# A change to a kernel

A Trainium2 kernel in raw Bass. Each change is traced through the code before it is run; then its result is given, and at the end why.

## The inputs

From the reference program:

~~~python
D_MODEL = 1024
BATCH = 1
SEQ = 512
DEPTH = 1
D_MIX = 2 * D_MODEL
D_POOL = D_MIX // 2
D_MLSTM = D_MIX - D_POOL
POOL_WINDOWS = (2, 4, 8, 16)
N_POOL_GROUPS = len(POOL_WINDOWS)
POOL_GROUP_DIM = D_POOL // N_POOL_GROUPS
N_HEADS = 4
HEAD_DIM = D_MLSTM // N_HEADS
QKV_BLOCK = 4
N_QKV_BLOCKS = D_MLSTM // QKV_BLOCK
CONV_WIDTH = 5
CHUNK = 128
N_DIRS = 2
EPS = 1e-6
NEG_INF = -1e30
DEPTH_2 = 2
N_MIXERS = 2
HEAD_DIM_2 = 64
ROPE_THETA = 10000.0
NORM_EPS = 1e-6
NSA_HEADS = 16
NSA_KV_HEADS = 4
CMP_LEN = 32
CMP_STRIDE = 16
CMP_HIDDEN = 256
SLC_LEN = 64
SLC_TOPK = 16
WIN_LEN = 512
FORCE_BONUS = 1e4
SLC_Q_CHUNK = 16
NSA_IN_DIM = NSA_HEADS * HEAD_DIM_2 + 6 * NSA_KV_HEADS * HEAD_DIM_2 + 3 * NSA_HEADS
SWA_HEADS = 16
SWA_KV_HEADS = 2
SWA_WINDOW = 128
SWA_IN_DIM = SWA_HEADS * HEAD_DIM_2 + 2 * SWA_KV_HEADS * HEAD_DIM_2
Q_BLOCK = 128
D_FF = 2816
CONV_WIDTH_2 = 3
N_A = (DEPTH_2 + 1) // 2
N_B = DEPTH_2 // 2
_drawn_inputs = setup_inputs
def setup_inputs(seed=0):
    out = dict(first_inputs(seed))
    for name, value in second_inputs(seed + 1).items():
        if name != "x":
            out[name + "_2"] = value
    return out
def setup_inputs(seed=0):
    import zlib
    import numpy as np
    out = dict(_drawn_inputs(seed))
    spreads = {}
    factors = {'conv_b': 3.187,
     'nsa_cmp_pe_2': 6.799,
     'nsa_gate_b_2': 3.787,
     'swa_b_qkv_2': 2.982,
     'swa_sinks_2': 59.28,
     'swa_b_o_2': 23.921,
     'ffn_conv_b_2': 3.977,
     'norm_mix_2': 6.056,
     'norm_ffn_2': 2.712,
     'norm_final_2': 7.768}
    for name, (base, spread) in spreads.items():
        noise = np.random.default_rng([zlib.crc32(name.encode()), seed]).standard_normal(out[name].shape)
        drawn = base * np.exp(spread * noise) if base else spread * noise
        out[name] = __import__('jax').numpy.asarray(drawn.astype(out[name].dtype))
    for name, factor in factors.items():
        out[name] = (out[name] * factor).astype(out[name].dtype)
    return out
~~~

## The kernel

This version passes the check below. Parts that the changes do not touch are left out, as marked.

~~~python
from contextlib import ExitStack
import numpy as np
import concourse.bass as bass
from concourse import mybir
F32 = mybir.dt.float32
F32R = mybir.dt.float32r
BF16 = mybir.dt.bfloat16
ALU = mybir.AluOpType
ACT = mybir.ActivationFunctionType
AX = mybir.AxisListType
P = 128
S = 512
NT = S // P
D = 1024
KT = D // P
EPS = 1e-6
# ... lines 17 to 22 left out
HQ = 16
DH = 64
NG = 4
CMP = 31
CP = 32
# ... lines 28 to 35 left out
W0, T0, _w, _t = {}, {}, 0, 0
for _name, _n in STAGES:
    W0[_name], T0[_name] = _w, _t
# ... lines 39 to 43 left out
X0, _x = {}, 0
for _name, _n in XST:
    X0[_name] = _x
    _x += _n
COLS, _c = {}, 0
# ... lines 49 to 52 left out
    COLS[_name] = _c
    _c += _n
NCOL = _c
# ... lines 56 to 59 left out
class Steps:
    def __init__(self, eng, sem):
        self.eng, self.sem, self.n, self.off = eng, sem, 0, 0
    def mark(self, ins):
        ins.then_inc(self.sem, 1)
        self.n += 1
        return self.n
    def wait(self, n=None):
        self.eng.wait_ge(self.sem, self.off + (self.n if n is None else n))
def build(nc, a):
    with ExitStack() as ctx:
        def sb(name, shape, dt=F32):
            return ctx.enter_context(nc.sbuf_tensor("sb_" + name, shape, dt))
        def sem(name):
            return ctx.enter_context(nc.semaphore(name))
        R = sb("resid", [P, KT, S])
        XH = sb("x_hi", [P, KT, S], F32R)
        XL = sb("x_lo", [P, KT, S], F32R)
# ... lines 78 to 80 left out
        cols = sb("cols", [P, NCOL])
        rows = sb("rows", [P, NROW])
        ident = sb("ident", [P, P])
        ones = sb("ones", [P, P])
# ... lines 85 to 87 left out
        rstd = sb("rstd", [P, S])
        small = sb("small", [P, 160])
        PS = ctx.enter_context(nc.psum_tensor("ps", [P, 8, S], F32))
        NA = 30712
        arena = sb("arena", [P, NA])
        def col(name, k=0):
            return cols[:, COLS[name] + k:COLS[name] + k + 1]
        def carve(at, *shape):
            n = int(np.prod(shape))
            v = arena[:, at:at + n]
            if len(shape) == 2:
                v = v.rearrange("p (a b) -> p a b", b=shape[1])
            if len(shape) == 3:
                v = v.rearrange("p (a b c) -> p a b c", b=shape[1], c=shape[2])
            if len(shape) == 4:
                v = v.rearrange("p (a b c d) -> p a b c d", b=shape[1], c=shape[2], d=shape[3])
            return v
# ... lines 105 to 124 left out
        ACOL = carve(o_nm + S, 8, DH)
# ... lines 126 to 132 left out
        SQ, RMS = carve(0, 2, S), carve(1024, S)
# ... lines 134 to 139 left out
        VS, VW = carve(o + 10240, NT, NG, 65), carve(o + 11280, NT, NG, 65)
        VN = 96
        v_rows = [arena[:, o + 10240 + 1040 * m:o + 10240 + 1040 * (m + 1) + VN - 65] for m in range(2)]
        v_pad = arena[:, o + 12320:o + 12352]
        o1 = o + 12352
        CW1 = [carve(o1 + 4096 * i, 16, 2 * P) for i in range(2)]
        OA = carve(o1, NT, 8, 2, DH)
        XB = [carve(o1 + 8192 + 2048 * i, 16, NG, CP) for i in range(2)]
        PE_ = carve(o1 + 8192, 2, 2, S)
        PT_ = carve(o1 + 10240, 2, 2, S)
        o2 = o1 + 12288
        CW2 = carve(o2, 2, 2, P)
        HID = [carve(o2 + 512 + 256 * i, 2, NG, CP) for i in range(2)]
# ... lines 153 to 158 stand in the diff
        PTC = [carve(o1 + 10240 + 512 * i, 4, P) for i in range(2)]
        assert o2 + 4416 <= NA
        MID = carve(o, FT, S)
        AP_ = carve(o + 11264, 2, S + 2)
# ... lines 163 to 166 left out
        nmx = small[:, 4:12].rearrange("p (a b) -> p a b", b=2)
        nmr = small[:, 12:20].rearrange("p (a b) -> p a b", b=2)
        esk = small[:, 20:28].rearrange("p (a b) -> p a b", b=2)
        ske = small[:, 28:36].rearrange("p (a b) -> p a b", b=2)
        rec = small[:, 36:44].rearrange("p (a b) -> p a b", b=2)
# ... lines 172 to 177 stand in the diff
        dn = sb("dn", [P, 4])
        consts_in = sem("consts_in")
        x_in = [sem(f"x_in{k}") for k in range(KT)]
        cols_in = sem("cols_in")
        raw_in = [sem(f"raw_in{i}") for i in range(RAW)]
        zero_set = sem("zero_set")
        hi_made = sem("hi_made")
        tile_split = sem("tile_split")
# ... lines 186 to 192 stand in the diff
        normed = sem("normed")
        down_added = sem("down_added")
        bd_ready = sem("bd_ready")
        pool_in = sem("pool_in")
        conv_ready, c_ready, mz_raw, mz_ready = sem("conv_ready"), sem("c_ready"), sem("mz_raw"), sem("mz_ready")
        pooled_ready, sz_ready, pool_mm, yp_ready = sem("pooled_ready"), sem("sz_ready"), sem("pool_mm"), sem("yp_ready")
        q_mm, q_out, vt_mm, vt_out, gate_mm, g16 = (sem(x) for x in ("q_mm", "q_out", "vt_mm", "vt_out", "gate_mm", "g16"))
        g_placed, f_rest, nm_ready, fm_ready, emt_ready, cols_mm, acol_ready = (
            sem(x) for x in ("g_placed", "f_rest", "nm_ready", "fm_ready", "emt_ready", "cols_mm", "acol_ready"))
        a_ready = sem("a_ready")
        m_bc, s_mm1, wd_ready, w_exp, p_ready, num_mm, num_out = (
            sem(x) for x in ("m_bc", "s_mm1", "wd_ready", "w_exp", "p_ready", "num_mm", "num_out"))
        var_ready, hstd, xhat, yt_mm, skip_ready, ym_ready = (
            sem(x) for x in ("var_ready", "hstd", "xhat", "yt_mm", "skip_ready", "ym_ready"))
        rope_in, kv_ready = sem("rope_in"), sem("kv_ready")
        tok_t, tok_out = sem("tok_t"), sem("tok_out")
        gt_raw, gt_ready = sem("gt_raw"), sem("gt_ready")
        xb_ready, hid_mm, hid_ready, cmp_mm, cmp_ready = (
            sem(x) for x in ("xb_ready", "hid_mm", "hid_ready", "cmp_mm", "cmp_ready"))
        cs_mm, cs_arg, cs_exp, cs_norm, cs_t, cs_tout, cs_o, cs_out = (
            sem(x) for x in ("cs_mm", "cs_arg", "cs_exp", "cs_norm", "cs_t", "cs_tout", "cs_o", "cs_out"))
        s_mm, nmax, p_exp, pt_mm, pt_d, pt_a, o_mm, o_done = (
            sem(x) for x in ("s_mm", "nmax", "p_exp", "pt_mm", "pt_d", "pt_a", "o_mm", "o_done"))
        oa_mm = sem("oa_mm")
        qb_raw, qb_ready = sem("qb_raw"), sem("qb_ready")
        ff_conv, ff_silu, mid_ready, down_mm = sem("ff_conv"), sem("ff_silu"), sem("mid_ready"), sem("down_mm")
        out_ready, out_done = sem("out_ready"), sem("out_done")
        block = ctx.enter_context(nc.Block())
        def psum(bank, n=S):
            return PS[:, bank, 0:n]
# ... lines 223 to 225 left out
        def _(sp):
            for k in range(KT):
                sp.dma_start(R[:, k, :], a["x"][:, k, :]).then_inc(x_in[k], 16)
# ... lines 229 to 240 left out
            for k in range(KT):
                sp.wait_ge(normed, KT + k + 1)
                sp.dma_start(a["out"][:, k, :], R[:, k, :]).then_inc(out_done, 16)
            sp.wait_ge(out_done, 16 * KT)
        @block.gpsimd
        def _(pool):
            def split(it, s, first=False):
                pool.wait_ge(raw_in[s], 16 * (it + 1))
                if not first:
                    pool.wait_ge(tile_used, 4 * it + (s - SPL + 1))
                nc.gpsimd.tensor_tensor(WH[:, s % SPL], raw[:, s], zero.unsqueeze(2).broadcast_to([P, KT, P]), ALU.add
                                        ).then_inc(hi_made, 1)
                pool.wait_ge(hi_made, 4 * it + (s + 1))
                nc.gpsimd.tensor_tensor(WL[:, s % SPL], raw[:, s], WH[:, s % SPL].bitcast(F32),
# ... lines 255 to 261 stand in the diff
                for s in range(RAW):
                    split(it, s)
            for s in range(NW % RAW):
                split(NW // RAW, s)
        @block.scalar
        def _(act):
            step = Steps(act, act_step)
            act.dma_start(cols[:], a["cols"]).then_inc(cols_in, 16)
            def constants():
                for dst, name in ((wqkv, "wqkv"), (bdm, "bdm"), (poolw, "pool_w"),
                                  (invc, "invc"), (wg, "wg"), (ident[:], "ident"), (rows[:], "rows"),
# ... lines 273 to 297 stand in the diff
            for j in range(KT):
                act.wait_ge(freed, 16 + j + 1)
                nc.scalar.activation(SZ[:, j], SZ[:, j], ACT.Silu).then_inc(sz_ready, 1)
            for j in range(KT):
                act.wait_ge(freed, 24 + j + 1)
                nc.scalar.activation(MZ[:, j], MZ[:, j], ACT.Silu).then_inc(mz_ready, 1)
            act.wait_ge(tile_used, W0["wo_pool"])
            for k in range(KT):
                act.wait_ge(yp_ready, k + 1)
                nc.scalar.copy(XH[:, k], SZ[:, k]).then_inc(xh_ready, 1)
            act.wait_ge(xl_ready, X0["wo_pool"] + KT)
# ... lines 309 to 323 left out
            step.wait()
            step.mark(nc.scalar.activation(t[64:128], t[64:128], ACT.Exp, scale=-1.0))
            step.wait()
            nc.scalar.activation(t[64:128], t[64:128], ACT.Ln, bias=1.0).then_inc(f_rest, 1)
            act.wait_ge(fm_ready, 1)
            nc.scalar.activation(gr[5][0:64], gr[4][0:64], ACT.Exp, scale=-1.0).then_inc(emt_ready, 1)
            act.wait_ge(acol_ready, 1)
            for h in range(HEADS):
                act.wait_ge(wd_ready, 2 * (h + 1))
                for j in range(NT):
                    for d in range(2):
# ... lines 335 to 337 left out
                        bias = ACOL[:, j, 32 * d + h:32 * d + h + 1]
# ... lines 339 to 341 left out
                        if others[1] > others[0]:
                            nc.scalar.activation(w[:, rest:rest + others[1] - others[0]],
                                                 PS[:, 6 + d, others[0]:others[1]], ACT.Exp, bias=bias)
                        nc.scalar.activation(w[:, dg:dg + P], WD[:, d, j], ACT.Exp, bias=bias).then_inc(w_exp, 1)
            for j in range(KT):
                nc.scalar.mul(C[:, j], C[:, j], col("skip", j)).then_inc(skip_ready, 1)
            act.wait_ge(var_ready, 1)
            nc.scalar.activation(rv[:], rv[:], ACT.Sqrt).then_inc(hstd, 1)
            act.wait_ge(tile_used, W0["wo_m"])
            for k in range(KT):
                act.wait_ge(ym_ready, k + 1)
                nc.scalar.copy(XH[:, k], MZ[:, k]).then_inc(xh_ready, 1)
# ... lines 354 to 361 stand in the diff
                                     ACT.Gelu_apprx_tanh).then_inc(hid_ready, 1)
            act.wait_ge(gt_raw, 1)
            nc.scalar.activation(GT, GT, ACT.Sigmoid).then_inc(gt_ready, 1)
            def c_exp(i):
# ... lines 366 to 400 left out
            def attention(units, v0, swa):
                def exps(v):
# ... lines 403 to 409 left out
                    nc.scalar.activation(PE_[:, v % 2, 0, 0:n], PS[:, 2 + 2 * (v % 2), 0:n], ACT.Exp,
                                         bias=nmr[:, v % 4, 0:1])
                    nc.scalar.activation(PE_[:, v % 2, 1, 0:n], PS[:, 3 + 2 * (v % 2), 0:n], ACT.Exp,
                                         bias=nmr[:, v % 4, 1:2]).then_inc(p_exp, 1)
# ... lines 414 to 425 left out
            def attention_out(stage, n0):
                act.wait_ge(tile_used, W0[stage])
                for c in range(KT):
                    act.wait_ge(oa_mm, n0 + c + 1)
                    nc.scalar.copy(XH[:, c], psum(2 + c % 2)).then_inc(xh_ready, 1)
            def ffn(layer):
# ... lines 432 to 435 left out
                x0, w0, wd = X0[f"down{layer}"], W0[f"gu{layer}"], W0[f"down{layer}"]
                for f in range(FT):
                    if f < 4:
                        act.wait_ge(tile_used, wd)
                    else:
                        act.wait_ge(tile_used, wd + f - 3)
                    act.wait_ge(mid_ready, layer * FT + f + 1)
# ... lines 443 to 455 stand in the diff
                bias = col("b_k") if j == 0 else col("b_q", j - 1) if j < 9 else col("b_v")
                nc.scalar.activation(b, b, ACT.Identity, bias=bias).then_inc(qb_ready, 1)
            act.wait_ge(tok_t, 6)
# ... lines 459 to 482 stand in the diff
                return (T0[stage] + j) % 2
# ... lines 484 to 490 stand in the diff
                        ins = nc.vector.scalar_tensor_tensor(R[:, k], psum(b), col(bias, k), R[:, k], ALU.add, ALU.add)
# ... lines 492 to 503 stand in the diff
                    BD[n], wqkv[:, n].unsqueeze(2).broadcast_to([P, KT, 32, 4]),
                    bdm.unsqueeze(1).unsqueeze(3).broadcast_to([P, KT, 32, 4]), ALU.mult))
            for dst, src in ((identb[:], ident[:]), (masks[:], masks32), (cmask[:], cmask32)):
# ... lines 507 to 511 left out
            step.wait()
            for j in range(KT):
                b = product("in", j)
                nc.vector.tensor_tensor(U[:, j, UPAD:UPAD + S], psum(b), rstd[:], ALU.mult).then_inc(freed, 1)
                dve.wait_ge(freed, j + 1)
                step.mark(nc.vector.tensor_scalar(C[:, j], U[:, j, 0:S], col("conv_w", j), col("conv_b", j), ALU.mult, ALU.add))
                for t in range(1, TAPS):
                    step.wait()
# ... lines 520 to 525 left out
            for j in range(KT):
# ... lines 527 to 532 left out
                nc.vector.tensor_tensor(x[:, 8:8 + S], psum(b), rstd[:], ALU.mult).then_inc(freed, 1)
                dve.wait_ge(freed, 8 + j + 1)
                src, dst, width, sh = x, s0, 536, 1
                while sh < w:
                    width -= sh
                    step.mark(nc.vector.tensor_tensor(dst[:, 0:width], src[:, 0:width], src[:, sh:sh + width], ALU.add))
                    step.wait()
                    src, dst, sh = dst, (s1 if dst is s0 else s0), 2 * sh
                step.mark(nc.vector.tensor_tensor(dst[:, 0:S], src[:, 8 - left:8 - left + S], invc[:, j // 2], ALU.mult))
                step.wait()
                nc.vector.tensor_tensor(pooled[:, j], dst[:, 0:S], x[:, 8:8 + S], ALU.subtract).then_inc(pooled_ready, 1)
            for j in range(KT):
                b = product("in", 16 + j)
                nc.vector.tensor_tensor(SZ[:, j], psum(b), rstd[:], ALU.mult).then_inc(freed, 1)
            dve.wait_ge(pooled_ready, KT)
            for j in range(KT):
                b = product("in", 24 + j)
                nc.vector.tensor_tensor(MZ[:, j], psum(b), rstd[:], ALU.mult).then_inc(freed, 1)
# ... lines 551 to 567 left out
            step.wait()
            step.mark(nc.vector.tensor_tensor_scan(F[0:32], one5[64:96], lf[64:96], 0.0, ALU.mult, ALU.add))
            step.mark(nc.vector.tensor_tensor_scan(F[32:64, ::-1], one5[96:128, ::-1], lf[96:128, ::-1], 0.0, ALU.mult, ALU.add))
            step.wait()
            nc.vector.tensor_tensor(A[0:64], PS[0:64, 6, :], F[0:64], ALU.subtract).then_inc(a_ready, 1)
# ... lines 573 to 576 left out
            step.wait()
            nc.vector.tensor_scalar(NM[0:64], M[0:64], -1.0, None, ALU.mult).then_inc(nm_ready, 1)
            nc.vector.tensor_tensor(FM[0:64], F[0:64], M[0:64], ALU.add).then_inc(fm_ready, 1)
# ... lines 580 to 584 left out
            def weights(h):
                for d in range(2):
                    dve.wait_ge(m_bc, 2 * h + d + 1)
                    nc.vector.tensor_tensor(WD[:, d], psum(6 + d).rearrange("p (j t) -> p j t", j=NT),
                                            masks[:, d].unsqueeze(1).broadcast_to([P, NT, P]), ALU.add).then_inc(wd_ready, 1)
# ... lines 590 to 600 left out
            def head_out(h):
                for i in range(NT):
                    for d in range(2):
# ... lines 604 to 608 left out
                        step.wait()
                        step.mark(nc.vector.tensor_tensor(dn[:, 1:2], PS[:, b, 256:257], dn[:, 0:1], ALU.max))
                        step.wait()
                        step.mark(nc.vector.reciprocal(dn[:, 2:3], dn[:, 1:2]))
                        step.wait()
# ... lines 614 to 621 left out
                    step.wait()
                    step.mark(nc.vector.bn_aggr(mv[:, 4 * h + i], bn6))
                    step.wait()
# ... lines 625 to 630 left out
            nc.vector.tensor_scalar(rv[:], mv[:, :, 1], EPS, None, ALU.add).then_inc(var_ready, 1)
            dve.wait_ge(hstd, 1)
            step.mark(nc.vector.reciprocal(rv[:], rv[:]))
            step.wait()
            for h in range(HEADS):
                for i in range(NT):
                    hh = H[:, i, HD * h:HD * (h + 1)]
                    nc.vector.tensor_scalar(hh, hh, mv[:, 4 * h + i, 0:1], rv[:, 4 * h + i:4 * h + i + 1],
                                            ALU.subtract, ALU.mult).then_inc(xhat, 1)
            for j in range(KT):
                dve.wait_ge(yt_mm, j + 1)
                dve.wait_ge(skip_ready, j + 1)
                dve.wait_ge(mz_ready, j + 1)
                step.mark(nc.vector.scalar_tensor_tensor(C[:, j], psum(2 + j % 2), col("mh", j), C[:, j], ALU.mult, ALU.add))
                step.wait()
# ... lines 646 to 667 stand in the diff
                if ropes[0]:
                    dve.wait_ge(rope_in, ropes[0])
                ropes[0] += 1
                step.mark(nc.vector.stream_shuffle(TS, src, swap))
                ins = nc.vector.scalar_tensor_tensor(TM, src, scale, c_, ALU.mult, ALU.mult)
# ... lines 673 to 676 left out
                step.wait()
                step.mark(nc.vector.scalar_tensor_tensor(TS, TS, scale, s_, ALU.mult, ALU.mult))
                step.wait()
                if signal is not None:
                    dve.wait_ge(signal, first)
                nc.vector.tensor_tensor(out, TM, TS, ALU.add).then_inc(rope_in, 1)
            def compression_input(kv, src):
                pe0 = COLS["pe_k" if kv == 0 else "pe_v"]
                for g in range(NG):
# ... lines 686 to 688 left out
                    for par in range(2):
                        for mh in range(2):
                            ins = nc.vector.tensor_tensor(
                                XB[kv][DH * par:DH * par + DH, 8 * mh:8 * mh + 8, g, 0:CMP],
                                tok[:, par, :, mh:mh + CMP],
                                pe[:, par, 8 * mh:8 * mh + 8].unsqueeze(2).broadcast_to([DH, 8, CMP]), ALU.add)
                            ins.then_inc(xb_ready, 1)
            t0 = T0["nsa"]
            for j, out in ((0, KC[:, 0]), (1, KC[:, 1])):
                rotary(psum(product("nsa", j)), csr, snr, out, 1.0, freed, t0 + j + 1)
            for j in range(2):
                nc.vector.tensor_tensor(VC[:, j], psum(product("nsa", 2 + j)), rstd[:], ALU.mult).then_inc(freed, 1)
            for n, out in enumerate((KS[:, 0], KS[:, 1], KW[:, 0], KW[:, 1])):
                rotary(psum(product("nsa", 4 + n)), csr, snr, out, 1.0, freed, t0 + 5 + n)
            dve.wait_ge(rope_in, 6)
# ... lines 704 to 712 stand in the diff
                if j >= 2:
                    dve.wait_ge(tok_t, j - 1)
                nc.vector.tensor_tensor((TS, TM)[j % 2], psum(b), rstd[:], ALU.mult).then_inc(freed, 1)
            def c_arg(i):
# ... lines 717 to 720 left out
                step.wait()
# ... lines 722 to 724 left out
                step.wait()
                step.mark(nc.vector.tensor_scalar(cst[:, 0], cst[:, 0], 1e20, None, ALU.min))
                step.wait()
# ... lines 728 to 737 left out
            def c_norm(i):
                dve.wait_ge(cs_exp, i + 1)
                step.mark(nc.vector.tensor_reduce(cst[:, 1], SX[i % 2], AX.X, ALU.add))
                step.wait()
                step.mark(nc.vector.tensor_scalar(cst[:, 1], cst[:, 1], 1e-30, None, ALU.max))
                step.wait()
                step.mark(nc.vector.reciprocal(cst[:, 2], cst[:, 1]))
                step.wait()
# ... lines 746 to 748 left out
                step.wait()
# ... lines 750 to 769 left out
            nc.vector.tensor_tensor(GT, psum(7).rearrange("p (t x) -> p t x", x=P)[:, :, 0:48],
                                    rows[:, 0:48].unsqueeze(1).broadcast_to([P, NT, 48]), ALU.add).then_inc(gt_raw, 1)
# ... lines 772 to 783 left out
            def attention(units, v0, swa):
                def maxima(v):
# ... lines 786 to 794 left out
                    step.wait()
# ... lines 796 to 798 left out
                    nc.vector.tensor_tensor(ske[:, v % 4], nmr[:, v % 4], nsk.rearrange("p (a b) -> p a b", a=2)[:, :, c],
                                            ALU.subtract).then_inc(qb_raw, 1)
# ... lines 801 to 807 left out
                def output(v):
# ... lines 809 to 811 left out
                    if swa:
                        dve.wait_ge(p_exp, v + 1)
                        step.mark(nc.vector.tensor_tensor(rec[:, 2], o_[:, :, DH], esk[:, v % 4], ALU.add))
                        step.wait()
# ... lines 816 to 818 left out
                    step.wait()
                    w = rec[:, 0]
                    if not swa:
                        g = GT[:, i].rearrange("p (g x) -> p g x", x=12)[:, 2 * (c // 4):2 * (c // 4) + 2, 3 * (c % 4) + 1 + m]
                        step.mark(nc.vector.tensor_tensor(rec[:, 1], rec[:, 0], g, ALU.mult))
                        step.wait()
# ... lines 825 to 846 left out
            def attention_out(stage, n0):
                for c in range(KT):
                    dve.wait_ge(oa_mm, n0 + c + 1)
                    lo(stage, c, psum(2 + c % 2))
            def ffn(layer):
# ... lines 852 to 855 left out
                step.wait()
                before = step.n
                with dve.Fori(0, FT // 2) as it:
                    step.off = 4 * it
                    for b in range(2):
                        w = [fcw[:, bass.ds(t * FT + b + 2 * it, 1)] for t in range(3)]
                        bias = fcb[:, bass.ds(b + 2 * it, 1)]
                        bank = (t0 + 2 * b) % 2
                        dve.wait_ge(tile_used, W0[st] + 4 * it + (2 * b + 1))
                        nc.vector.tensor_tensor(AP_[:, b, 2:2 + S], psum(bank), rstd[:], ALU.mult).then_inc(freed, 1)
                        dve.wait_ge(freed, t0 + 4 * it + (2 * b + 1))
                        step.mark(nc.vector.tensor_scalar(CV[:, b], AP_[:, b, 0:S], w[0], bias, ALU.mult, ALU.add))
                        step.wait()
                        step.mark(nc.vector.scalar_tensor_tensor(CV[:, b], AP_[:, b, 1:1 + S], w[1], CV[:, b], ALU.mult, ALU.add))
                        step.wait()
                        nc.vector.scalar_tensor_tensor(CV[:, b], AP_[:, b, 2:2 + S], w[2], CV[:, b], ALU.mult, ALU.add
                                                       ).then_inc(ff_conv, 1)
                        dve.wait_ge(tile_used, W0[st] + 4 * it + (2 * b + 2))
                        nc.vector.tensor_tensor(TU[:, b], psum(1 - bank), rstd[:], ALU.mult).then_inc(freed, 1)
                        dve.wait_ge(freed, t0 + 4 * it + (2 * b + 2))
# ... lines 876 to 879 left out
                for f in range(FT):
                    dve.wait_ge(xh_ready, X0[f"down{layer}"] + f + 1)
                    nc.vector.tensor_tensor(XL[:, f % 4], MID[:, f], XH[:, f % 4].bitcast(F32), ALU.subtract).then_inc(xl_ready, 1)
                for k in range(KT):
                    if k < KT - 1:
                        dve.wait_ge(down_mm, (KT - 1) * layer + k + 1)
                    else:
                        dve.wait_ge(tile_used, W0[f"down{layer}"] + FT)
# ... lines 888 to 897 stand in the diff
            t0 = T0["swa"]
            for j in range(10):
                b = product("swa", j)
                if j >= 2:
                    dve.wait_ge(rope_in, 14 + j - 1)
                nc.vector.tensor_tensor(TB[:, j % 2], psum(b), rstd[:], ALU.mult).then_inc(freed, 1)
                if j >= 1:
                    dve.wait_ge(qb_ready, j)
                    rotary(TB[:, (j - 1) % 2], cs, sn, KS[:, 0] if j == 1 else QN[:, j - 2],
# ... lines 907 to 926 stand in the diff
            def channel_major(stage, j, n, xname=None):
                w, t = W0[stage] + j, T0[stage] + j
                x = X0[xname or stage]
                wait_bank(t)
                pe.wait_ge(tile_split, w + 1)
                s = w % SPL
                for k in range(KT):
                    if j == 0:
                        pe.wait_ge(xh_ready, x + k + 1)
                        pe.wait_ge(xl_ready, x + k + 1)
                    out = psum(t % 2)
                    mm(out, WH[:, s, k], XH[:, k], start=(k == 0), stop=False)
                    mm(out, WH[:, s, k], XL[:, k], start=False, stop=False)
                    ins = mm(out, WL[:, s, k], XH[:, k], start=False, stop=(k == KT - 1))
                ins.then_inc(tile_used, 1)
            def linear(stage, n=KT, q=None):
# ... lines 943 to 949 stand in the diff
                    pe.wait_ge(tok_out, bank_free - 1)
                for i in range(NT):
                    ins = nc.tensor.transpose(PS[:, 7, P * i:P * (i + 1)], src[:, P * i:P * (i + 1)], ident[:])
                ins.then_inc(tok_t, 1)
            def head_scores(h):
                for j in range(NT):
                    if h >= 1:
                        pe.wait_ge(p_ready, 8 * (h - 1) + 2 * j + 2)
                    for e in range(2):
                        ins = mm(psum(2 + j), K1[:, 2 * h + e, P * j:P * (j + 1)], Q1[:, 2 * h + e], start=(e == 0), stop=(e == 1))
# ... lines 960 to 972 left out
            for j in range(KT + 1):
                if j < KT:
                    pe.wait_ge(c_ready, j + 1)
                    for n, src in enumerate((C[:, j], C[:, j], U[:, j, UPAD:UPAD + S])):
                        if j >= 1:
                            pe.wait_ge(q_out, 3 * (j - 1) + n + 1)
                        mm(psum(2 + n), BD[n][:, j].rearrange("p a b -> p (a b)"), src, start=True, stop=True).then_inc(q_mm, 1)
# ... lines 980 to 992 left out
            mm(psum(6), place_w[0:16], G16[0:16], start=True, stop=True).then_inc(g_placed, 1)
# ... lines 994 to 1031 left out
            for h in range(HEADS):
# ... lines 1033 to 1039 left out
                pe.wait_ge(freed, T0["wo_pool"] + POOL_TILES[h][-1] + 1)
                numerators(h)
            pe.wait_ge(xhat, 16)
            for j in range(KT):
                if j >= 2:
                    pe.wait_ge(ym_ready, j - 1)
                for i in range(NT):
# ... lines 1047 to 1053 stand in the diff
            for kv in range(2):
                for ht in range(2):
                    for m in range(16):
                        ins = mm(PS[:, 2 + kv, P * ht:P * (ht + 1)], CW1[kv][:, m, P * ht:P * (ht + 1)],
                                 XB[kv][:, m].rearrange("p g c -> p (g c)"), start=(m == 0), stop=(m == 15))
                ins.then_inc(hid_mm, 1)
            channel_major("nsa", 16, 21)
            pe.wait_ge(hid_ready, 2)
            for ht in range(2):
                ins = mm(PS[:, 4, 0:P], CW2[:, 0, ht], HID[0][:, ht].rearrange("p g c -> p (g c)"), start=(ht == 0), stop=(ht == 1))
# ... lines 1064 to 1125 left out
            pe.wait_ge(freed, T0["nsa_o"])
# ... lines 1127 to 1178 left out
            def attention_out(stage, n0, units):
                pe.wait_ge(o_done, units)
                for c in range(KT):
                    if c >= 2:
                        pe.wait_ge(xl_ready, X0[stage] + c - 1)
# ... lines 1184 to 1270 left out
def _layout(i):
# ... lines 1272 to 1279 left out
    kv = lambda n: nw[:, HQ * DH + 256 * n:HQ * DH + 256 * (n + 1)]
# ... lines 1281 to 1283 left out
    nsa = np.concatenate([kv(0)[:, k4], kv(1), kv(2)[:, k4], kv(4)[:, k4], nw[:, :HQ * DH][:, rot(head_nsa)],
                          gates, kv(3), kv(5)], 1)
    sw, sbias = f["swa_w_qkv_2"][0], f["swa_b_qkv_2"][0]
    swa = np.concatenate([sw[:, HQ * DH:HQ * DH + P][:, k2], sw[:, :HQ * DH][:, rot(head_swa)], sw[:, HQ * DH + P:]], 1)
# ... lines 1288 to 1338 left out
~~~

## The check

Each version is built for the chip and then run in the instruction-level simulator with its race detector on. The run must end, and the outputs must be finite and agree with the reference within bounds. A version can fail by a data race, a semaphore race, a deadlock, NaN or inf, wrong values, a read of memory that it has not written, or a refusal by the build. The simulator fills memory that was never written with NaN and refuses most reads of bytes that still belong to an earlier tile.

## Change 1, to the kernel above

~~~diff
--- before.py
+++ after.py
@@ -153,6 +153,7 @@
         HIDR = carve(o2 + 1024, NG, 2, 2 * CP)
         BDK = carve(o2 + 1536, 2, P)
         BDV = carve(o2 + 1792, 2, 4, DH)
+        RS1 = carve(o2 + 2304, S)
         TS, TM = carve(o2 + 3200, S), carve(o2 + 3712, S)
         GT = carve(o2 + 4224, NT, 48)
         SX = [carve(o1 + 8192 + 512 * i, HQ, CP) for i in range(2)]
@@ -172,6 +173,7 @@
         nsk = small[:, 44:60]
         cst = small[:, 60:108].rearrange("p (a b) -> p a b", b=16)
         bn6 = small[:, 108:114]
+        eps = small[:, 120:121]
         zero = sb("zero", [P, KT])[:, :]
         mv = sb("mv", [P, 16, 2])
         rv = sb("rv", [P, 16])
@@ -186,7 +188,8 @@
         tile_used = sem("tile_used")
         freed = sem("freed")
         xh_ready, xl_ready = sem("xh_ready"), sem("xl_ready")
-        sq_ready, sq_sum, rms_ready, std_ready = sem("sq_ready"), sem("sq_sum"), sem("rms_ready"), sem("std_ready")
+        sq_ready, sq_acc, sq_sum, std_ready = sem("sq_ready"), sem("sq_acc"), sem("sq_sum"), sem("std_ready")
+        gains_ready, ms_ready = sem("gains_ready"), sem("ms_ready")
         rstd_ready = sem("rstd_ready")
         dve_step = sem("dve_step")
         act_step = sem("act_step")
@@ -255,7 +258,8 @@
                                         ALU.subtract).then_inc(tile_split, 1)
             nc.gpsimd.memset(zero, 0.0).then_inc(zero_set, 1)
             nc.gpsimd.memset(ones[:], 1.0).then_inc(zero_set, 1)
-            pool.wait_ge(zero_set, 2)
+            nc.gpsimd.memset(eps, EPS).then_inc(zero_set, 1)
+            pool.wait_ge(zero_set, 3)
             for s in range(RAW):
                 split(0, s, first=s < SPL)
             with pool.Fori(1, NW // RAW) as it:
@@ -273,25 +277,30 @@
                                   (masks32, "masks"), (cmask32, "cmask"),
                                   (place_w[0:16], "place")):
                     act.dma_start(dst, a[name]).then_inc(consts_in, 16)
-            def norm(q, ready, gain=None, x=None, used=0, late=False):
-                if gain:
-                    if used:
-                        act.wait_ge(tile_used, used)
-                    for k in range(KT):
-                        act.wait_ge(*ready(k))
-                        nc.scalar.mul(XH[:, k], R[:, k], col(gain, k)).then_inc(xh_ready, 1)
-                if late:
-                    constants()
+            def square(q, k, ready=None):
+                if ready:
+                    act.wait_ge(*ready(k))
+                if k == 0 and q:
+                    act.wait_ge(rstd_ready, q)
+                if k >= 3:
+                    act.wait_ge(sq_acc, 7 * q + k - 2)
+                nc.scalar.activation(SQ[:, k % 2] if k else RMS, R[:, k], ACT.Square).then_inc(sq_ready, 1)
+            def times_gain(ready, gain, used=0):
+                if used:
+                    act.wait_ge(tile_used, used)
                 for k in range(KT):
-                    if not gain:
-                        act.wait_ge(*ready(k))
-                    if 8 * q + k >= 2:
-                        act.wait_ge(sq_sum, 8 * q + k - 1)
-                    nc.scalar.activation(SQ[:, k % 2], R[:, k], ACT.Square).then_inc(sq_ready, 1)
-                act.wait_ge(rms_ready, q + 1)
-                nc.scalar.activation(RMS, RMS, ACT.Sqrt).then_inc(std_ready, 1)
+                    act.wait_ge(*ready(k))
+                    nc.scalar.mul(XH[:, k], R[:, k], col(gain, k)).then_inc(xh_ready, 1)
+            def root(q):
+                act.wait_ge(sq_sum, q + 1)
+                nc.scalar.activation(RMS, psum(7), ACT.Sqrt, scale=1.0 / D, bias=eps).then_inc(std_ready, 1)
             act.wait_ge(cols_in, 16)
-            norm(0, lambda k: (x_in[k], 16), "g_in", late=True)
+            times_gain(lambda k: (x_in[k], 16), "g_in")
+            constants()
+            for k in range(KT):
+                square(0, k)
+            act.wait_ge(zero_set, 3)
+            root(0)
             for j in range(KT):
                 act.wait_ge(conv_ready, j + 1)
                 nc.scalar.activation(C[:, j], C[:, j], ACT.Silu).then_inc(c_ready, 1)
@@ -354,8 +363,22 @@
             act.wait_ge(xl_ready, X0["wo_m"] + KT)
             for dst, name in ((cs, "cos"), (sn, "sin"), (CW1[0], "cmp_w1k"), (CW1[1], "cmp_w1v"), (CW2, "cmp_w2")):
                 act.dma_start(dst, a[name]).then_inc(consts_in, 16)
-            norm(1, lambda k: (freed, T0["wo_m"] + k + 1))
-            norm(2, lambda k: (normed, k + 1), "g_mix0", used=W0["nsa"])
+            act.wait_ge(rstd_ready, 1)
+            act.wait_ge(gains_ready, 1)
+            def two_squares(k):
+                act.wait_ge(freed, T0["wo_m"] + k + 1)
+                if k >= 2:
+                    act.wait_ge(sq_acc, 7 + 2 * (k - 1))
+                nc.scalar.activation(SQ[:, 0] if k else RMS, R[:, k], ACT.Square).then_inc(sq_ready, 1)
+                nc.scalar.activation(SQ[:, 1] if k else rstd[:], R[:, k], ACT.Square, scale=col("g_out", k)
+                                     ).then_inc(sq_ready, 1)
+            for k in range(KT - 1):
+                two_squares(k)
+            times_gain(lambda k: (freed, T0["wo_m"] + k + 1), "g_mix0", W0["nsa"])
+            two_squares(KT - 1)
+            root(1)
+            act.wait_ge(ms_ready, 1)
+            nc.scalar.activation(RMS, RMS, ACT.Sqrt, scale=1.0 / D, bias=eps).then_inc(std_ready, 1)
             for kv in range(2):
                 act.wait_ge(hid_mm, kv + 1)
                 nc.scalar.activation(HID[kv], PS[:, 2 + kv, 0:2 * P].rearrange("p (a b c) -> p a b c", a=2, b=NG),
@@ -443,13 +466,21 @@
                     nc.scalar.copy(XH[:, f % 4], MID[:, f]).then_inc(xh_ready, 1)
             attention(NSA_UNITS, 0, False)
             attention_out("nsa_o", 0)
-            norm(3, lambda k: (freed, T0["nsa_o"] + k + 1), "g_ffn0", used=W0["gu0"])
+            done = lambda k: (freed, T0["nsa_o"] + k + 1)
+            for k in range(KT - 1):
+                square(3, k, done)
+            times_gain(done, "g_ffn0", W0["gu0"])
+            square(3, KT - 1)
+            root(3)
             ffn(0)
             act.wait_ge(mid_ready, FT)
             act.wait_ge(tile_used, W0["swa"])
             for dst, name in ((cs, "cos"), (sn, "sin")):
                 act.dma_start(dst, a[name]).then_inc(consts_in, 16)
-            norm(4, lambda k: (down_added, k + 1), "g_mix1", used=W0["swa"])
+            times_gain(lambda k: (down_added, k + 1), "g_mix1", W0["swa"])
+            for k in range(KT):
+                square(4, k)
+            root(4)
             for j in range(10):
                 act.wait_ge(freed, T0["swa"] + j + 1)
                 b = TB[:, j % 2]
@@ -459,24 +490,37 @@
             nc.scalar.copy(VS[:, :, 0:2, 0:DH], psum(7).rearrange("p (t g d) -> p t g d", t=NT, d=DH)).then_inc(tok_out, 1)
             attention(SWA_UNITS, len(NSA_UNITS), True)
             attention_out("swa_o", KT)
-            norm(5, lambda k: (freed, T0["swa_o"] + k + 1), "g_ffn1", used=W0["gu1"])
+            done = lambda k: (freed, T0["swa_o"] + k + 1)
+            for k in range(KT - 1):
+                square(5, k, done)
+            times_gain(done, "g_ffn1", W0["gu1"])
+            square(5, KT - 1)
+            root(5)
             ffn(1)
-            norm(6, lambda k: (down_added, KT + k + 1))
+            for k in range(KT):
+                square(6, k, lambda k: (down_added, KT + k + 1))
+            root(6)
         @block.vector
         def _(dve):
             step = Steps(dve, dve_step)
-            def norm(q, x=None, gain=None):
-                if gain:
-                    for k in range(KT):
-                        dve.wait_ge(xh_ready, X0[x] + k + 1)
-                        nc.vector.scalar_tensor_tensor(XL[:, k], R[:, k], col(gain, k), XH[:, k].bitcast(F32),
-                                                       ALU.mult, ALU.subtract).then_inc(xl_ready, 1)
-                if q == 2:
-                    dve.wait_ge(normed, KT)
-                dve.wait_ge(sq_sum, 8 * (q + 1))
-                nc.vector.tensor_scalar(RMS, psum(7), 1.0 / D, EPS, ALU.mult, ALU.add).then_inc(rms_ready, 1)
+            def split_rest(x, gain):
+                for k in range(KT):
+                    dve.wait_ge(xh_ready, X0[x] + k + 1)
+                    nc.vector.scalar_tensor_tensor(XL[:, k], R[:, k], col(gain, k), XH[:, k].bitcast(F32),
+                                                   ALU.mult, ALU.subtract).then_inc(xl_ready, 1)
+            def add_square(q, k):
+                dve.wait_ge(sq_ready, 8 * q + k + 1)
+                if 7 * q + k > 1:
+                    dve.wait_ge(sq_acc, 7 * q + k - 1)
+                nc.vector.tensor_tensor(RMS, RMS, SQ[:, k % 2], ALU.add).then_inc(sq_acc, 1)
+            def add_two_squares(k):
+                for n, total in enumerate((RMS, rstd[:])):
+                    dve.wait_ge(sq_ready, 8 + 2 * k + n + 1)
+                    dve.wait_ge(sq_acc, 7 + max(2 * (k - 2) + n + 1, 0))
+                    nc.vector.tensor_tensor(total, total, SQ[:, n], ALU.add).then_inc(sq_acc, 1)
+            def inverse(q, out):
                 dve.wait_ge(std_ready, q + 1)
-                nc.vector.reciprocal(rstd[:], RMS).then_inc(rstd_ready, 1)
+                nc.vector.reciprocal(out, RMS).then_inc(rstd_ready, 1)
                 dve.wait_ge(rstd_ready, q + 1)
             def product(stage, j):
                 dve.wait_ge(tile_used, W0[stage] + j + 1)
@@ -484,7 +528,7 @@
             def lo(stage, k, src):
                 dve.wait_ge(xh_ready, X0[stage] + k + 1)
                 nc.vector.tensor_tensor(XL[:, k], src, XH[:, k].bitcast(F32), ALU.subtract).then_inc(xl_ready, 1)
-            def add_residual(stage, bias=None, tiles=range(KT)):
+            def add_residual(stage, bias=None, tiles=range(KT), behind=None):
                 for k in tiles:
                     b = product(stage, k)
                     if bias:
@@ -492,12 +536,17 @@
                     else:
                         ins = nc.vector.tensor_tensor(R[:, k], psum(b), R[:, k], ALU.add)
                     ins.then_inc(freed, 1)
-            def norm_in_place(gain, n0):
-                for k in range(KT):
-                    nc.vector.scalar_tensor_tensor(R[:, k], R[:, k], col(gain, k), rstd[:], ALU.mult, ALU.mult
-                                                   ).then_inc(normed, 1)
+                    if behind and k >= 1:
+                        behind(k - 1)
+            def norm_tile(k, gain, by):
+                nc.vector.scalar_tensor_tensor(R[:, k], R[:, k], col(gain, k), by, ALU.mult, ALU.mult).then_inc(normed, 1)
             dve.wait_ge(cols_in, 16)
-            norm(0, "in", "g_in")
+            split_rest("in", "g_in")
+            for k in range(1, KT):
+                add_square(0, k)
+            g2 = cols[:, COLS["g_mix0"]:COLS["g_mix0"] + KT]
+            nc.vector.tensor_tensor(g2, g2, cols[:, COLS["g_out"]:COLS["g_out"] + KT], ALU.mult).then_inc(gains_ready, 1)
+            inverse(0, rstd[:])
             dve.wait_ge(consts_in, 16 * 10)
             for n in range(3):
                 step.mark(nc.vector.tensor_tensor(
@@ -646,22 +695,36 @@
                 nc.vector.tensor_tensor(MZ[:, j], C[:, j], MZ[:, j], ALU.mult).then_inc(ym_ready, 1)
             for k in range(KT):
                 lo("wo_m", k, MZ[:, k])
-            add_residual("wo_m")
-            norm(1)
-            norm_in_place("g_out", 0)
-            norm(2, "nsa", "g_mix0")
+            def behind_wo_m(k):
+                if k >= 1:
+                    add_two_squares(k)
+                if k == 1:
+                    for kv in range(2):
+                        step.mark(nc.vector.memset(XB[kv], 0.0))
+                if k == 2:
+                    step.mark(nc.vector.memset(BDV, 0.0))
+                    step.mark(nc.vector.memset(VS[:, :, :, DH:DH + 1], 1.0))
+                    step.mark(nc.vector.memset(VW[:, :, :, DH:DH + 1], 1.0))
+                    step.mark(nc.vector.memset(v_pad, 0.0))
+                    step.mark(nc.vector.memset(BDK, 0.0))
+            add_residual("wo_m", behind=behind_wo_m)
+            dve.wait_ge(gains_ready, 1)
+            split_rest("nsa", "g_mix0")
+            add_two_squares(KT - 1)
+            inverse(1, RS1)
+            dve.wait_ge(sq_sum, 3)
+            step.mark(nc.vector.tensor_tensor(RMS, psum(6), RS1, ALU.mult))
+            step.wait()
+            nc.vector.tensor_tensor(RMS, RMS, RS1, ALU.mult).then_inc(ms_ready, 1)
+            inverse(2, rstd[:])
+            step.mark(nc.vector.tensor_tensor(rstd[:], rstd[:], RS1, ALU.mult))
+            step.wait()
             dve.wait_ge(consts_in, 16 * 15)
             rotary_tables = [(csr, cs), (snr, sn)]
             for dst, src in rotary_tables:
                 step.mark(nc.vector.tensor_tensor(dst, src, rstd[:], ALU.mult))
-            for kv in range(2):
-                step.mark(nc.vector.memset(XB[kv], 0.0))
-            step.mark(nc.vector.memset(BDV, 0.0))
-            step.mark(nc.vector.memset(VS[:, :, :, DH:DH + 1], 1.0))
-            step.mark(nc.vector.memset(VW[:, :, :, DH:DH + 1], 1.0))
-            step.mark(nc.vector.memset(v_pad, 0.0))
-            step.mark(nc.vector.memset(BDK, 0.0))
             step.wait()
+            dve.wait_ge(xl_ready, X0["nsa"] + KT)
             swap = [p ^ 16 for p in range(32)]
             ropes = [0]
             def rotary(src, c_, s_, out, scale, signal, first=None):
@@ -704,9 +767,11 @@
             dve.wait_ge(freed, t0 + 4)
             compression_input(0, KC)
             for n in range(4):
+                norm_tile(n, "g_out", RS1)
                 rotary(psum(product("nsa", 8 + n)), csr, snr, QN[:, n], float(DH) ** -0.5, freed, t0 + 9 + n)
             compression_input(1, VC)
             for n in range(4, 8):
+                norm_tile(n, "g_out", RS1)
                 rotary(psum(product("nsa", 8 + n)), csr, snr, QN[:, n], float(DH) ** -0.5, freed, t0 + 9 + n)
             def tokens(j):
                 b = product("nsa", 16 + j)
@@ -888,10 +953,16 @@
                     nc.vector.tensor_tensor(R[:, k], psum(k), R[:, k], ALU.add).then_inc(down_added, 1)
             attention(NSA_UNITS, 0, False)
             attention_out("nsa_o", 0)
-            add_residual("nsa_o")
-            norm(3, "gu0", "g_ffn0")
+            dve.wait_ge(normed, KT)
+            add_residual("nsa_o", behind=lambda k: k and add_square(3, k))
+            split_rest("gu0", "g_ffn0")
+            add_square(3, KT - 1)
+            inverse(3, rstd[:])
             ffn(0)
-            norm(4, "swa", "g_mix1")
+            split_rest("swa", "g_mix1")
+            for k in range(1, KT):
+                add_square(4, k)
+            inverse(4, rstd[:])
             step.mark(nc.vector.tensor_scalar(nsk, rows[:, 48:64], -1.0, None, ALU.mult))
             step.mark(nc.vector.memset(VS[:, :, :, DH:DH + 1], 1.0))
             dve.wait_ge(consts_in, 16 * 17)
@@ -907,20 +978,28 @@
                            1.0 if j == 1 else float(DH) ** -0.5, None)
             attention(SWA_UNITS, len(NSA_UNITS), True)
             attention_out("swa_o", KT)
-            add_residual("swa_o", "b_o")
-            norm(5, "gu1", "g_ffn1")
+            add_residual("swa_o", "b_o", behind=lambda k: k and add_square(5, k))
+            split_rest("gu1", "g_ffn1")
+            add_square(5, KT - 1)
+            inverse(5, rstd[:])
             ffn(1)
-            norm(6)
-            norm_in_place("g_fin", KT)
+            for k in range(1, KT):
+                add_square(6, k)
+            inverse(6, rstd[:])
+            for k in range(KT):
+                norm_tile(k, "g_fin", rstd[:])
         @block.tensor
         def _(pe):
             mm = nc.tensor.matmul
             def norm(q):
-                for k in range(KT):
-                    pe.wait_ge(sq_ready, 8 * q + k + 1)
-                    if k == 0 and q == 0:
-                        pe.wait_ge(zero_set, 2)
-                    mm(psum(7), ones[:], SQ[:, k % 2], start=(k == 0), stop=(k == KT - 1)).then_inc(sq_sum, 1)
+                pe.wait_ge(sq_acc, 7 * (q + 1))
+                if q == 0:
+                    pe.wait_ge(zero_set, 2)
+                mm(psum(7), ones[:], RMS, start=True, stop=True).then_inc(sq_sum, 1)
+            def two_norms():
+                pe.wait_ge(sq_acc, 7 * 3)
+                mm(psum(7), ones[:], RMS, start=True, stop=True).then_inc(sq_sum, 1)
+                mm(psum(6), ones[:], rstd[:], start=True, stop=True).then_inc(sq_sum, 1)
             def wait_bank(t):
                 if t >= 2:
                     pe.wait_ge(freed, t - 1)
@@ -943,7 +1022,7 @@
                 for j in range(n):
                     channel_major(stage, j, n)
                     if j == 0 and q is not None:
-                        norm(q)
+                        two_norms() if q == 2 else norm(q)
             def turn_values(n, src, ready, value, bank_free):
                 pe.wait_ge(ready, value)
                 if bank_free:
@@ -1047,7 +1126,6 @@
                     ins = nc.tensor.transpose(PS[:, 2 + j % 2, P * i:P * (i + 1)], H[:, i, P * j:P * (j + 1)], ident[:])
                 ins.then_inc(yt_mm, 1)
             linear("wo_m")
-            norm(1)
             linear("nsa", 16, 2)
             pe.wait_ge(xb_ready, 32)
             pe.wait_ge(consts_in, 16 * 15)
~~~

### Trace

1. Hunks in order.
   - `RS1 = carve(o2 + 2304, S)` is new, and so is `eps = small[:, 120:121]`.
   - `rms_ready` goes; `sq_acc`, `gains_ready` and `ms_ready` come.
   - Pool gains a third memset on `zero_set`.
   - ACT: `square`, `times_gain`, `root` and `two_squares` replace `norm`, and SQ, RMS and rstd are written.
   - DVE: `split_rest`, `add_square`, `add_two_squares`, `inverse` and `norm_tile`. The XB, BDV, VS, VW, v_pad and BDK memsets move into `wo_m`, and the R scaling moves among the query rotaries.
   - PE: one ones-matmul per norm into bank 7. `two_norms` also uses bank 6, and the separate `norm(1)` goes.

2. Space for RS1. BDV is 2*4*64 = 512 words, o2+1792..2304. RS1 is o2+2304..2816 and TS starts at o2+3200. All printed o2 carves clear it. XB and PT_ end at o1+12288 = o2. Other carves (105 to 139, 163 to 166) are partly left out. `eps` is column 120; printed users of `small` end at 114, and its width is 160.

3. `zero_set`. Pool waits for 3, ACT waits for 3 before `root(0)` reads eps, and PE still waits for 2. Can value 2 be met by zero plus eps, leaving ones unset? The three memsets come from one Pool queue, and the Trainium skill's PSUM page calls the GpSimd queue strict FIFO. Each core takes them in order, and an instruction's completion needs all eight cores, so the first two increments belong to zero and ones.

4. Norm 0. ACT square 0 writes RMS (`sq_ready` 1), squares 1 and 2 write SQ[1] and SQ[0], and square 3 waits `sq_acc` 1, which is the add that read SQ[1]. Square 7 waits 5, the add of k=5, same slot. DVE add 1 waits `sq_ready` 2; add 2 waits 3 and `sq_acc` 1; add 7 waits 8 and 6. PE waits 7, then `sq_sum` becomes 1. `root(0)` waits 1 before overwriting RMS, so the matmul has read it. `inverse` waits `std_ready` 1. PE's first product needs `xl_ready`, and `split_rest` precedes the adds, so no cycle forms.

5. Gains. `g2` multiplies g_mix0 by g_out in place. ACT waits `gains_ready` 1 before `two_squares` and `times_gain`, and DVE waits it before `split_rest`. ACT's earlier cols reads are for g_in and other names. No printed line needs the unmultiplied g_mix0.

6. Doubled norm, counts. `sq_ready` starts at 8 and `sq_acc` at 7.
   - k=0: ACT waits `freed` wo_m+1 and writes RMS and rstd. Could earlier rstd readers be live? They are DVE products, and each increments `freed` before this count. RMS's last reader is covered by `rstd_ready` 1, as are the last SQ readers.
   - k=1: ACT sets 11 and 12. The adds wait 11 and 12 with `sq_acc` 7 and 7, making 9.
   - k=2: ACT waits 9, so both slots were read. The adds wait 13 and 14 with `sq_acc` 8 and 9, the previous adds into the same totals.
   - k=7: ACT waits 19; adds 1 to 6 give 7+12 = 19. The adds wait 23 and 24, reaching 21. PE waits 21.

7. Doubled norm, liveness. `behind(k-1)` runs after product k, so adds 1 to 6 run after products 2 to 7. ACT two_squares(6) needs only product 6 and `sq_acc` 17. `times_gain` then waits tile_used W0["nsa"]: all wo_m tiles. Their banks are freed by products independent of XH for nsa. `split_rest` precedes add 7 on DVE, while `times_gain` precedes square 7 on ACT: consistent order. PE computes nsa tile 0, which needs all XH and XL, then `two_norms`. It closes.

8. Doubled norm, data. `sq_sum` becomes 2 (bank 7), then 3 (bank 6). `root(1)` waits 2 and reads bank 7, possibly while PE writes bank 6: separate banks. DVE `inverse(1, RS1)` completes at `rstd_ready` 2. It then waits `sq_sum` 3 before reading bank 6 and, later, before overwriting rstd, PE's moving operand. `step.wait()` separates the two multiplications. `ms_ready` 1 releases ACT's Sqrt, `std_ready` is 3, and `inverse(2)` follows. Values: bank 6 holds the sum of (R*g_out)^2; times RS1 squared, /D, +EPS, root is the second norm's deviation. The product scale is rstd*RS1 over R*g_out*g_mix0, matching the two norms in sequence.

9. Bank reuse. Bank 6 was last used by the mixing phase: DVE's `WD` add and ACT's exps. Wo_m work follows that phase through w_exp, numerators and xhat; the `p_ready` producer lines are left out. Afterwards nsa tile 2 waits for `freed` of nsa tile 0. That follows `inverse(2)`, so later writes to banks 6 and 7 come after the reads.

10. Moved memsets. Do they overwrite live mixing buffers? At behind(1), product 2 of wo_m has been taken. PE needed every `xl_ready` for wo_m, so all `lo` reads of MZ are complete, and ACT's MZ copies are complete through `xh_ready`. H was transposed before `yt_mm`, and C was consumed before `ym_ready`. XB starts where CW1's DMA region ends, o1+8192, so the DMA is disjoint. Each memset is marked, and the `step.wait()` after the csr and snr products covers them before `compression_input` writes XB.

11. Moved scaling. Four `norm_tile` calls, then four, give `normed` 8. Are there pending R readers? ACT's squares finished at `sq_ready` 24, its gains at `xh_ready`, and DVE's split reads at the new `xl_ready` X0["nsa"]+KT wait. RS1 is complete from `inverse`. `dve.wait_ge(normed, KT)` stands before nsa_o adds to R. The final eight make 16, which the output DMAs expect through KT + k + 1.

12. Norms 3 to 6. Norm 3 starts at `sq_ready` 24 and `sq_acc` 21, as 8q and 7q give. Square(3,0) waits `rstd_ready` 3, which three inverses supply; this protects RMS and both SQ slots. Adds 1 to 6 sit behind the residual, and square 7 waits 26 after add 5, already issued. PE norm(3) waits 28 and `root(3)` waits `sq_sum` 4 = 1+2+1. Norm 6 ends at `sq_acc` 49 and `sq_sum` 7. PE's call sites for 3, 4, 5 and 6 are left out; `norm(q)` keeps its name. Bank 7 is now written later than before, after all squares, so down's read of bank 7 at k=7 is past.

13. Operand rules. Square with `scale=col(...)` is a [P,1] pointer operand, which ScalarE takes, and so is `bias=eps`. `tensor_tensor(RMS, psum(6), RS1)` has one PSUM input. ones, RMS and rstd are fp32 like the old SQ, one 2 KiB bank each. Summing squares in fp32 on DVE costs no meaningful accuracy.

14. Weighing. No step ended in a fault. The riskiest new access is ACT writing the k=0 square into rstd during wo_m, closed by `act.wait_ge(freed, T0["wo_m"] + k + 1)` before it and `dve.wait_ge(sq_sum, 3)` before its reuse. What remains is an alias of RS1 or eps in unprinted lines. The forecast is that the version passes.

Verdict before the run: it passes the check (chance of passing: 82 in 100).

### Result

The version passed the check.

## Why change 1 passed

A near version failed with a data race:

~~~text
PsumBankConflict: PSUM bank conflict (core 0): DVE READ(ps) and the earlier PE WRITE(ps) both use PSUM bank 6, partitions 0-31, and nothing orders them: the earlier instruction is PE instruction #1436 and engine DVE is only synchronized with PE instructions through #1435.
Prior Instruction I-6839 :  PE Matmult out=[dt.float32@ps_set+3072:[[4096, 128], [1, 512]]] in=[dt.float32@sb_rstd_set:[[512, 128], [1, 512]], dt.float32@sb_ones_set:[[128, 128], [1, 128]]] start_tensor_calc=True stop_tensor_calc=True tile_size=(128, 128) tile_position=(0, 0)  update:S[sq_sum]++1
[cut]
~~~

From that version to this one:

~~~diff
--- before.py
+++ after.py
@@ -713,4 +713,5 @@
             add_two_squares(KT - 1)
             inverse(1, RS1)
+            dve.wait_ge(sq_sum, 3)
             step.mark(nc.vector.tensor_tensor(RMS, psum(6), RS1, ALU.mult))
             step.wait()
~~~

The riskiest place is the doubled norm. `two_norms()` issues two matmuls. The first, into bank 7, takes `sq_sum` to 2; the second, into bank 6 with `rstd[:]` as moving operand, takes it to 3.

ACT's `root(1)` waits only for 2. So `std_ready` 2, and with it `inverse(1, RS1)`, tells DVE that the bank 7 matmul is done and nothing about the bank 6 one. `dve.wait_ge(sq_sum, 3)` supplies the missing order before `psum(6)` is read. It also stands before `inverse(2, rstd[:])` overwrites that matmul's operand.

The near version lacks just this line. Its message names the pair: the DVE read of bank 6 and PE instruction #1436, a Matmult with `sb_rstd_set` as input and `update:S[sq_sum]++1`. DVE was synchronized only through #1435, which by the code's order is likely the bank 7 matmul.

The deciding rule comes from the message and the PSUM skill page: accesses by two engines to one bank and quadrant need an order. That page makes an overlap a hardware collision. In addition, a DVE read ahead of the matmul would take whatever bank 6 held before. The near version's effect on a chip is not run.

The trace in hindsight. Step 8 decided it: it puts `sq_sum` at 2, then 3, and closes both the read of bank 6 and the overwrite of rstd with the wait for 3. Step 14 names that same wait. The counts in steps 4, 6 and 12 recount correctly: `sq_acc` 7, 9, 19, 21, 28 and 49; `sq_ready` 24; `sq_sum` 7 at the end. Steps 2, 9 and 12 rested partly on left-out lines (other carves, the `p_ready` producers, PE call sites). The result settles, for the simulated run, the doubts about an alias of RS1 or eps.

To carry over. When one norm's matmul becomes two that increment the same semaphore, check that each reader on another engine waits for the count of the matmul whose bank it reads; a chain through an engine that waited for the first count does not cover the second.
